# A change to a kernel

A Trainium2 kernel in Tile. Each change is traced through the code before it is run; then its result is given, and at the end why.

## The inputs

From the reference program:

~~~python
D_MODEL = 1024
BATCH = 1
SEQ = 256
DEPTH = 1
HEAD_DIM = 64
ROPE_THETA = 10000.0
EPS = 1e-6
NEG_INF = -1e30
DIL_GROUPS = ((128, 1), (512, 4), (2048, 16))
N_DIL_GROUPS = 3
DIL_HEADS_PER_GROUP = 4
DIL_HEADS = N_DIL_GROUPS * DIL_HEADS_PER_GROUP
DIL_WIDTH = DIL_HEADS * HEAD_DIM
DIL_OUT = DIL_HEADS_PER_GROUP * HEAD_DIM
DIFF_HEADS = D_MODEL // (2 * HEAD_DIM)
DIFF_QK_WIDTH = DIFF_HEADS * 2 * HEAD_DIM
DIFF_V_WIDTH = DIFF_HEADS * 2 * HEAD_DIM
DIFF_Q_BLOCK = 128
N_BRANCHES = 2
GATE_WIDTH = N_BRANCHES * D_MODEL
IN_WIDTH = 3 * DIL_WIDTH + 2 * DIFF_QK_WIDTH + DIFF_V_WIDTH + GATE_WIDTH
IN_SPLITS = (DIL_WIDTH, 2 * DIL_WIDTH, 3 * DIL_WIDTH,
             3 * DIL_WIDTH + DIFF_QK_WIDTH,
             3 * DIL_WIDTH + 2 * DIFF_QK_WIDTH,
             3 * DIL_WIDTH + 2 * DIFF_QK_WIDTH + DIFF_V_WIDTH)
PEER_HEADS = 8
PEER_N_KEYS = 128
PEER_N_EXPERTS = PEER_N_KEYS * PEER_N_KEYS
PEER_TOPK = 16
PEER_QUERY_DIM = 256
PEER_CHUNK = 128
CHUNK = 64
def setup_inputs(seed=0):
    out = dict(first_inputs(seed))
    for name, value in second_inputs(seed + 1).items():
        if name != "x":
            out[name + "_2"] = value
    return out
def setup_inputs(seed=0):
    import zlib
    import numpy as np
    out = dict(_drawn_inputs(seed))
    spreads = {}
    factors = {'norm1_g': 4.375,
     'b_gate': 6.56,
     'qn_a': 7.009,
     'kn_a': 8.0,
     'qn_b': 7.135,
     'kn_b': 8.0,
     'lam_q1': 2.89,
     'lam_q2': 8.0,
     'lam_k2': 4.349,
     'subln_g': 4.967,
     'norm2_g': 2.798,
     'hgrn_norm_2': 3.943,
     'xattn_norm_2': 7.337,
     'mem_norm_2': 3.67,
     'b_group_2': 23.988,
     'b_expert_2': 45.721,
     'final_norm_2': 8.021,
     'ffn_norm_2': 7.932}
    for name, (base, spread) in spreads.items():
        noise = np.random.default_rng([zlib.crc32(name.encode()), seed]).standard_normal(out[name].shape)
        drawn = base * np.exp(spread * noise) if base else spread * noise
        out[name] = __import__('jax').numpy.asarray(drawn.astype(out[name].dtype))
    for name, factor in factors.items():
        out[name] = (out[name] * factor).astype(out[name].dtype)
    return out
~~~

## The kernel

This version passes the check below. Parts that the changes do not touch are left out, as marked.

~~~python
import math
from contextlib import ExitStack
import numpy as np
import concourse.bass as bass
import concourse.tile as tile
from concourse import mybir
F32 = mybir.dt.float32
F32R = mybir.dt.float32r
I32 = mybir.dt.int32
U32 = mybir.dt.uint32
AF = mybir.ActivationFunctionType
OP = mybir.AluOpType
AX = mybir.AxisListType
ET = mybir.EngineType
PSUM = bass.MemoryType.PSUM
EPS = 1e-6
T = 256
D = 1024
# ... lines 19 to 38 left out
def _cols(v):
    return np.ascontiguousarray(np.asarray(v).reshape(-1, 128).T)
def _rows(v):
    return np.ascontiguousarray(np.broadcast_to(np.asarray(v).reshape(1, -1), (128, np.asarray(v).size)))
def _tok(w, n=512):
    K, N = w.shape
    j = 1024 // n
    return np.ascontiguousarray(w.reshape(K // (128 * j), j, 128, N // n, n).transpose(3, 0, 2, 1, 4)).reshape(
        N // n, K // (128 * j), 128, 1024)
def _stat(w):
    K, N = w.shape
    return np.ascontiguousarray(w.reshape(8, 128, N // 128, 128).transpose(2, 1, 0, 3)).reshape(N // 128, 128, 1024)
def pack(a):
    a = {k: np.asarray(v) for k, v in a.items()}
    r = {}
    x = a["x"][0]
    r["x"] = np.ascontiguousarray(x.reshape(2, 128, D))
    lam = np.zeros((4, 128), np.float32)
    for i, n in enumerate(("lam_q1", "lam_k1", "lam_q2", "lam_k2")):
        lam[i, :64] = a[n][0]
    src = {"c": a["c"][0], "b_ada": a["b_ada"][0], "norm1_g": a["norm1_g"][0], "norm2_g": a["norm2_g"][0],
           "subln_g": a["subln_g"][0], "mix_norm": a["mix_norm_2"][0], "xattn_norm": a["xattn_norm_2"][0],
           "mem_norm": a["mem_norm_2"][0], "ffn_norm": a["ffn_norm_2"][0], "hgrn_norm": a["hgrn_norm_2"][0],
           "conv_w": a["conv_w_2"][0], "hgrn_lb": a["hgrn_lb_2"], "lam": lam}
    r["cols"] = np.concatenate([_cols(src[n]) for n, _ in _COLS], axis=1)
    inv_freq = np.float32(1.0) / (10000.0 ** (np.arange(0, 64, 2) / 64)).astype(np.float32)
    srcr = {"qn_a": a["qn_a"][0], "kn_a": a["kn_a"][0], "qn_b": a["qn_b"][0], "kn_b": a["kn_b"][0],
            "inv_freq": inv_freq}
    r["rowsa"] = np.concatenate([_rows(srcr[n]) for n, _ in _ROWS_A], axis=1)
    r["b_gate"] = _rows(a["b_gate"][0])
    r["pos"] = np.ascontiguousarray(a["positions"][0].reshape(2, 128).T)
    r["ident"] = np.eye(128, dtype=np.float32)
    i = np.arange(T)
    dd = i[:, None] - i[None, :]
    masks = np.stack([np.abs(dd) <= 64, dd % 4 == 0, dd % 16 == 0], axis=1)
    masks = np.where(masks, 0.0, -1e30).astype(np.float32)
    r["masks"] = np.ascontiguousarray(masks.reshape(2, 128, 768))
    r["w_ada"] = np.ascontiguousarray(a["w_ada"][0].reshape(8, 128, 6, D).transpose(2, 0, 1, 3))
    r["b_g"] = _rows(a["b_ada"][0].reshape(6, D)[2])
    w = a["w_in"][0]
    qa, ka, va = w[:, 0:768], w[:, 768:1536], w[:, 1536:2304]
    qb, kb, vb = w[:, 2304:3328], w[:, 3328:4352], w[:, 4352:5376]
    gl = w[:, 5376:]
    r["w_qk"] = _tok(np.concatenate([qa, ka, qb, kb], axis=1))
    v = np.concatenate([va, vb], axis=1)
    r["w_v"] = _tok(v[:, :1536])
    r["w_v2"] = _tok(v[:, 1536:], 256)
    r["w_gl"] = _tok(gl)
    r["w_pa"] = _tok(a["w_proj_a"][0])
    r["w_pb"] = _tok(a["w_proj_b"][0])
    r["w_out"] = _tok(a["w_out"][0])
    r["w_query"] = np.ascontiguousarray(_stat(a["w_query"][0]).reshape(8, 2, 128, 1024).transpose(0, 2, 1, 3)).reshape(
        8, 128, 2048)
    r["skT"] = np.ascontiguousarray(a["sub_keys"][0].transpose(3, 0, 1, 2)).reshape(128, 8, 256)
    r["iota"] = _rows(np.arange(128, dtype=np.float32))
    r["uv"] = np.concatenate([a["expert_u"][0], a["expert_v"][0]], axis=1)
    w = a["w_in_2"][0]
    cb, cc, cx, hq, hf, hi, hg = [w[:, i * 512:(i + 1) * 512] for i in range(7)]
    r["w_zq"] = _stat(np.concatenate([hf, hq], axis=1))
    r["w_vg"] = _tok(np.concatenate([hi, hg], axis=1))
    r["w_conv"] = _stat(np.concatenate([cc, cx, cb], axis=1))
    r["w_out2"] = _tok(a["w_out_2"][0])
    s, t = np.arange(128)[:, None], np.arange(128)[None, :]
    lev = [s == t] + [((t // b) % 2 == 1) & (s // b == t // b - 1) for b in (1, 2, 4, 8, 16, 32, 64)]
    r["levels"] = np.ascontiguousarray(np.stack(lev, axis=1).astype(np.int32))
    r["mem"] = np.ascontiguousarray(a["mem_2"][0].reshape(2, 128, D))
    r["w_k"] = _stat(a["w_kv_2"][0][:, :D])
    r["w_vx"] = _tok(a["w_kv_2"][0][:, D:])
    r["w_q"] = _stat(a["w_q_2"][0])
    r["w_o"] = _tok(a["w_o_2"][0])
    wr = np.concatenate([a["w_group_2"][0], a["w_expert_2"][0]], axis=1)
    r["w_route"] = np.ascontiguousarray(wr.reshape(8, 128, 20).transpose(1, 0, 2)).reshape(128, 160)
    r["b_route"] = _rows(np.concatenate([a["b_group_2"][0], a["b_expert_2"][0]]))
    r["ffn"] = _rows(a["ffn_norm_2"][0])
    r["before"] = (s < t).astype(np.float32)
    gu = [a[n][0].reshape(8, 2, 4, 2, 128, 512).transpose(0, 2, 4, 1, 3, 5).reshape(8, 4, 128, 2048)
          for n in ("w_gate_2", "w_up_2")]
    r["w_gu"] = np.ascontiguousarray(np.stack(gu, axis=1))
    r["w_dn"] = np.ascontiguousarray(
        a["w_down_2"][0].reshape(8, 2, 4, 128, D).transpose(0, 2, 3, 1, 4)).reshape(8, 4, 128, 2048)
    r["final"] = _rows(a["final_norm_2"])
    return r
def build(tc, I, out):
    nc = tc.nc
    V, S, G, PE, SY = nc.vector, nc.scalar, nc.gpsimd, nc.tensor, nc.sync
    es = ExitStack()
    def pool(name, bufs=1, space=None, side=None):
        kw = {}
        if space is not None:
            kw["space"] = space
        if side is not None:
            kw["side"] = side
        return tc.tile_pool(name=name, bufs=bufs, **kw)
    with es:
        const = es.enter_context(pool("const"))
        st = {"behind": (), "ahead": [], "loads": 0}
        def stream(stack, raw, hi, lo, na=None):
            if na:
                st["acc"] = stack.enter_context(pool("acc", na, PSUM))
                st["aux"] = stack.enter_context(pool("aux", 8 - na, PSUM))
# ... lines 139 to 143 left out
        smp = es.enter_context(pool("small", 4))
# ... lines 145 to 158 left out
        def unit(src):
# ... lines 160 to 162 left out
            with behind():
                S.copy(hi, raw)
                V.tensor_sub(lo, raw, hi.bitcast(F32))
            return hi, lo
        def mm3(jobs, late):
            for ps, a, b, first, last in jobs:
                PE.matmul(ps, a[0], b[0], start=first, stop=False)
                PE.matmul(ps, a[late], b[1 - late], start=False, stop=False)
            for ps, a, b, first, last in jobs:
                PE.matmul(ps, a[1 - late], b[late], start=False, stop=last)
        def acc():
            return st["acc"].tile([128, 512], F32, name="acc", tag="acc")
        def aux():
            return st["aux"].tile([128, 512], F32, name="aux", tag="aux")
        def small(w, name, dt=F32, bufs=None):
            return smp.tile([128, w], dt, name=name, tag=name, bufs=bufs)
        def split_chunk(x):
            h = st["hi"].tile([128, D], F32R, name="xnh", tag="hi")
            l = st["lo"].tile([128, D], F32R, name="xnl", tag="lo")
            with behind():
                S.copy(h, x)
                return (h, l), V.tensor_sub(l, x, h.bitcast(F32))
        def tok_gen(aT, src, ks, n, use, tail=False):
            j = 1024 // n
            pss = [acc()[:, 0:n] for _ in range(2)]
            def jobs(u, w, c):
                sl = slice(c * 128, (c + 1) * 128)
                for k in range(u * j, (u + 1) * j):
                    ns = slice((k - u * j) * n, (k - u * j + 1) * n)
                    yield (pss[c], (aT[0][:, k, sl], aT[1][:, k, sl]), (w[0][:, ns], w[1][:, ns]),
                           k == 0, k == ks - 1)
            nu = ks // j
            for u in range(nu - 2 if tail else nu):
# ... lines 196 to 199 left out
                yield
            if tail:
# ... lines 202 to 205 left out
                yield
        def tok_block(aT, src, ks, n=512, tail=False):
            got = []
            for _ in tok_gen(aT, src, ks, n, got.extend, tail):
                pass
            return got
        def stat_unit(ps, w, aT):
            jobs = []
            for k in range(8):
                ks = slice(k * 128, (k + 1) * 128)
                jobs.append((ps, (w[0][:, ks], w[1][:, ks]), (aT[0][:, k, :], aT[1][:, k, :]), k == 0, k == 7))
# ... lines 217 to 221 left out
        def split(hi, lo, ps):
            S.copy(hi, ps)
            V.tensor_sub(lo, ps, hi.bitcast(F32))
        def split_evac(hl, k0, n, ps, A=None, B=None, tmp=None):
            if A is None:
                split(*[t[:, k0:k0 + n].rearrange("p a b -> p (a b)") for t in hl], ps)
                return
            for i in range(n):
                p = ps[:, i * T:(i + 1) * T]
                hi, lo = hl[0][:, k0 + i, :], hl[1][:, k0 + i, :]
                a = A[:, k0 + i:k0 + i + 1] if A.shape[-1] > 1 else A
                if B is None:
                    S.mul(hi, p, a)
                    V.scalar_tensor_tensor(lo, p, a, hi.bitcast(F32), op0=OP.mult, op1=OP.subtract)
                else:
                    b = B[:, k0 + i:k0 + i + 1]
                    S.activation(hi, p, AF.Identity, bias=b, scale=a)
                    h32 = tmp.tile([128, T], F32, name="h32", tag="h32")
                    V.tensor_scalar(h32, p, a, b, op0=OP.mult, op1=OP.add)
                    V.tensor_sub(lo, h32, hi.bitcast(F32))
        def turn(pss, x, c):
            for q, ps in enumerate(pss):
                for i in range(2):
                    k = 2 * q + i
                    PE.transpose(ps[:, i * T + c * 128:i * T + (c + 1) * 128], x[:, k * 128:(k + 1) * 128], ident)
        def to_T(hl, xs, nk, A=None, B=None, tmp=None):
            for k in range(0, nk, 2):
                ps = aux()
                for c in range(2):
                    turn([ps], xs[c][:, k * 128:], c)
                split_evac(hl, k, 2, ps, A, B, tmp)
        def rstd_of(ssq, w, n):
            ms = small(w, "ms")
            V.tensor_scalar(ms, ssq, 1.0 / n, EPS, op0=OP.mult, op1=OP.add)
            r = small(w, "rstd")
            G.tensor_tensor(r, ms, neghalf[:, 0:w], op=OP.pow)
            return r
        def norm_chunk(x, xn, gain=None):
            sq = small(2, "ssq2")
            for h in range(2):
                hs = slice(h * 512, (h + 1) * 512)
                last = S.activation(xn[:, hs], x[:, hs], AF.Square, accum_out=sq[:, h:h + 1])
            ssq = small(1, "ssq")
            V.tensor_add(ssq, sq[:, 0:1], sq[:, 1:2])
            r = rstd_of(ssq, 1, D)
            if gain is None:
                return last, V.tensor_scalar(xn, x, r, None, op0=OP.mult)
            return last, V.scalar_tensor_tensor(xn, x, r, gain, op0=OP.mult, op1=OP.mult)
        def norm(xs, tmp, name):
            xn = [tmp.tile([128, D], F32, name=f"{name}{c}") for c in range(2)]
# ... lines 272 to 274 left out
        class Turned:
            def __init__(self, xn):
                self.pss, self.xn = None, xn
            def chunk(self, x, c, gain=None):
                st["behind"] = norm_chunk(x, self.xn[c], gain)
                if self.pss is None:
                    self.pss = [aux() for _ in range(4)]
                turn(self.pss, self.xn[c], c)
            def evac(self, hl, A, B, tmp):
                for q, ps in enumerate(self.pss):
                    split_evac(hl, 2 * q, 2, ps, A, B, tmp)
        def hl_tiles(p, nk, name):
            return tuple(p.tile([128, nk, T], F32R, name=name + x, tag=name + x) for x in "hl")
        cols = const.tile([128, NCOL], F32, name="cols")
        SY.dma_start(cols, I["cols"])
        xd = dramp.tile([2, 128, D], F32, name="xd")
        kdram = dramp.tile([8, 128, T], F32, name="kdram")
        vdram = dramp.tile([2, 128, D], F32, name="vdram")
        def col(n, i=0, w=None):
            o, ww = COL[n]
            return cols[:, o + i:o + (ww if w is None else i + w)]
        ident = const.tile([128, 128], F32, name="ident")
        iota = const.tile([128, 128], F32, name="iota")
        before = const.tile([128, 128], F32, name="before")
# ... lines 299 to 302 left out
        xs = [const.tile([128, D], F32, name=f"x{c}") for c in range(2)]
# ... lines 304 to 306 left out
        def ada(v, tmp, row=None, ring="raw"):
            a = tmp.tile([128, D], F32, name="ada", tag="ada", bufs=1)
            for k in range(8):
                raw = load(I["w_ada"][v, k], ring)
                if k == 0:
                    V.tensor_scalar(a, raw, csil[:, 0:1], None, op0=OP.mult)
                else:
                    V.scalar_tensor_tensor(a, raw, csil[:, k:k + 1], a, op0=OP.mult, op1=OP.add)
                yield
            if row is not None:
                for h in range(2):
                    sl = slice(h * 512, (h + 1) * 512)
                    ps = (acc if v < 5 else aux)()
                    PE.matmul(ps, ones, a[:, sl], start=True, stop=True)
                    V.tensor_add(row[:, sl], ps, row[:, sl])
                return
            ps = (acc if v < 5 else aux)()
            for k in range(8):
                PE.matmul(ps[:, k:k + 1], a[:, k * 128:(k + 1) * 128], ones[:, 0:1], start=True, stop=True)
            V.tensor_add(mods[:, v * 8:(v + 1) * 8], ps[:, 0:8], col("b_ada", v * 8, 8))
        def gain_shift(v_sc, gname, name):
            a = const.tile([128, 8], F32, name=name)
            V.tensor_scalar(a, mods[:, v_sc * 8:(v_sc + 1) * 8], 1.0, None, op0=OP.add)
            V.tensor_mul(a, a, col(gname))
            return a
        def chain(*gs):
            for g in gs:
                yield from g
        pe_ = ExitStack()
        with ExitStack() as ph:
            stream(es, 0, 0, 0, 4)
            stream(ph, 4, 3, 3)
# ... lines 339 to 345 stand in the diff
            hT = hl_tiles(hTp, 8, "hT")
            with pool("xnp") as xnp, pool("xnt", 2) as t0, pool("rawa", 4) as xnp_a:
                SY.dma_start(ident, I["ident"])
                me = [xnp.tile([128, D], F32, name=f"mem{c}") for c in range(2)]
                for c in range(2):
                    SY.dma_start(me[c], I["mem"][c])
                for c in range(2):
                    SY.dma_start(xs[c], I["x"][c])
                mT = hl_tiles(xnp, 8, "memT")
                to_T(mT, norm(me, xnp, "mn"), 8, col("mem_norm"), None, t0)
                st["rawa"] = xnp_a
                a01 = chain(ada(1, t0, ring="rawa"), ada(0, t0, ring="rawa"))
                def key(j):
                    ps = stat_tile(I["w_k"][j], mT)
                    t = t0.tile([128, T], F32, name="kt", tag="kt")
                    S.copy(t, ps)
                    S.dma_start(kdram[j], t)
                def vals():
                    for nb in range(2):
                        def use(pss, nb=nb):
                            for c in range(2):
                                t = t0.tile([128, 512], F32, name="vtm", tag="vtm")
                                S.copy(t, pss[c])
                                S.dma_start(vdram[c, :, nb * 512:(nb + 1) * 512], t)
                        yield from tok_gen(mT, I["w_vx"][nb], 8, 512, use)
                vs = vals()
                for j in range(16):
# ... lines 373 to 375 left out
                    for _ in range(18 * (j + 1) // A_N - 18 * j // A_N):
                        next(a01, 0)
                for _ in chain(vs, a01):
                    pass
                A1 = gain_shift(1, "norm1_g", "A1")
                to_T(hT, xn, 8, A1, mods[:, 0:8], t0)
            with ExitStack() as ph3:
                b0 = ph3.enter_context(pool("b0"))
                tp = ph3.enter_context(pool("b0t", 2))
                rowsa = b0.tile([128, NROWA], F32, name="rowsa")
                pos_i = b0.tile([128, 2], I32, name="pos_i")
                masks = b0.tile([128, 2, 768], F32, name="masks")
# ... lines 388 to 392 left out
                posf = b0.tile([128, 2], F32, name="posf")
                V.tensor_copy(posf, pos_i)
                ang = b0.tile([128, 2, 32], F32, name="ang")
                for c in range(2):
                    V.tensor_scalar(ang[:, c, :], row("inv_freq"), posf[:, c:c + 1], None, op0=OP.mult)
                kk = b0.tile([128, 2, 32], F32, name="kk")
                V.tensor_scalar(kk, ang, 1.0 / (2 * math.pi), None, op0=OP.mult)
                V.tensor_scalar(kk, kk, 12582912.0, None, op0=OP.add)
                V.tensor_scalar(kk, kk, -12582912.0, None, op0=OP.add)
                c1 = 6.28125
                c2 = float(np.float32(np.round((2 * math.pi - c1) * 2 ** 20) / 2 ** 20))
                c3 = 2 * math.pi - c1 - c2
                for cc in (c1, c2, c3):
                    V.scalar_tensor_tensor(ang, kk, -cc, ang, op0=OP.mult, op1=OP.add)
                pi32 = 3.1415925
                V.tensor_scalar(ang, ang, pi32, -pi32, op0=OP.min, op1=OP.max)
                sin = b0.tile([128, 2, 32], F32, name="sin")
                cos = b0.tile([128, 2, 32], F32, name="cos")
                halfpi = b0.tile([128, 1], F32, name="halfpi")
# ... lines 412 to 414 left out
                S.activation(cos, cos, AF.Sin, bias=halfpi, scale=-1.0)
                rC = b0.tile([128, 4, 2, 64], F32, name="rC")
                rS = b0.tile([128, 4, 2, 64], F32, name="rS")
                for kd, n in enumerate(("qn_a", "kn_a", "qn_b", "kn_b")):
                    g = row(n)
                    sc = 0.125 if kd % 2 == 0 else 1.0
                    for c in range(2):
                        V.scalar_tensor_tensor(rC[:, kd, c].rearrange("p (a b) -> p a b", a=2),
                                               g.rearrange("p (a b) -> p a b", a=2), sc,
                                               cos[:, c, None, :].to_broadcast([128, 2, 32]),
                                               op0=OP.mult, op1=OP.mult)
                        V.scalar_tensor_tensor(rS[:, kd, c, 0:32], g[:, 32:64], -sc, sin[:, c, :],
                                               op0=OP.mult, op1=OP.mult)
                        V.scalar_tensor_tensor(rS[:, kd, c, 32:64], g[:, 0:32], sc, sin[:, c, :],
                                               op0=OP.mult, op1=OP.mult)
                qkT = b0.tile([128, 28, T], F32, name="qkT")
                SEG = {0: [(0, 8, 0)], 1: [(0, 4, 0), (4, 8, 1)], 2: [(0, 8, 1)], 3: [(0, 8, 2)], 4: [(0, 8, 2)],
                       5: [(0, 8, 3)], 6: [(0, 8, 3)]}
                def turn_qk(nb, c, t1):
                    pt = aux()
                    for k in range(4):
                        PE.transpose(pt[:, k * 128:(k + 1) * 128],
                                     t1[:, 2 * k:2 * k + 2].rearrange("p h e -> p (h e)"), ident)
                    S.copy(qkT[:, 4 * nb:4 * nb + 4, c * 128:(c + 1) * 128],
                           pt.rearrange("p (a b) -> p a b", a=4))
                def qk(nb, pss):
                    last = None
                    for c in range(2):
                        ps = pss[c].rearrange("p (h e) -> p h e", h=8)
                        sq = tp.tile([128, 8, 64], F32, name="sq", tag="ta")
                        ssq = small(8, "ssq8")
                        S.activation(sq, ps, AF.Square)
                        V.tensor_reduce(ssq, sq, axis=AX.X, op=OP.add)
                        r = rstd_of(ssq, 8, 64)
                        t1 = tp.tile([128, 8, 64], F32, name="t1", tag="tb")
                        t2 = tp.tile([128, 8, 64], F32, name="t2", tag="tc")
                        for h0, h1, kd in SEG[nb]:
                            n = h1 - h0
                            V.tensor_mul(t1[:, h0:h1], ps[:, h0:h1], rC[:, kd, c, None, :].to_broadcast([128, n, 64]))
                            for a in range(2):
                                V.tensor_mul(t2[:, h0:h1, a * 32:(a + 1) * 32], ps[:, h0:h1, (1 - a) * 32:(2 - a) * 32],
                                             rS[:, kd, c, None, a * 32:(a + 1) * 32].to_broadcast([128, n, 32]))
                        V.tensor_add(t1, t1, t2)
                        V.tensor_mul(t1, t1, r.unsqueeze(2).to_broadcast([128, 8, 64]))
                        if last is not None:
                            turn_qk(nb, 0, last)
                        last = t1
                        yield
                    turn_qk(nb, 1, last)
                pend = iter(())
                for nb in range(7):
                    pss = []
                    for _ in tok_gen(hT, I["w_qk"][nb], 8, 512, pss.extend):
                        next(pend, 0)
                    for _ in pend:
                        pass
                    pend = qk(nb, pss)
                SY.dma_start(masks, I["masks"].rearrange("c p f -> p c f"))
                SY.dma_start(gates[0], I["b_gate"])
                SY.dma_start(g1row, I["b_g"])
                vt = b0.tile([128, 2, 1792], F32, name="vt")
                VADA = 3
                rest = chain(ada(2, hTp, g1row), ada(4, hTp), ada(3, hTp), ada(5, hTp))
                for nb in range(4):
                    n = 512 if nb < 3 else 256
                    def use(pss, nb=nb, n=n):
                        for c in range(2):
                            S.copy(vt[:, c, nb * 512:nb * 512 + n], pss[c])
                    for u, _ in enumerate(tok_gen(hT, I["w_v"][nb] if nb < 3 else I["w_v2"][0], 8, n, use)):
# ... lines 484 to 530 stand in the diff
                pl = aux()
                PE.matmul(pl[:, 0:2], ones, lamc, start=True, stop=True)
                el = const.tile([128, 2], F32, name="el")
                S.activation(el, pl[:, 0:2], AF.Exp)
                nlam = const.tile([128, 1], F32, name="nlam")
                V.tensor_sub(nlam, el[:, 1:2], el[:, 0:1])
                lam_init = 0.8 - 0.6 * math.exp(-0.3 * 0)
                V.tensor_scalar(nlam, nlam, -lam_init, None, op0=OP.add)
                sg8 = const.tile([128, 1], F32, name="sg8")
                V.tensor_scalar(sg8, col("subln_g"), 1.0 - lam_init, None, op0=OP.mult)
                on = {}
                def diff_a(hp, c):
                    s1, s2 = aux(), aux()
                    for i in range(2):
                        h = 2 * hp + i
                        for b, s in ((0, s1), (1, s2)):
                            p0 = b * 64
                            PE.matmul(s[:, i * 256:(i + 1) * 256],
                                      qkT[p0:p0 + 64, 12 + h, c * 128:(c + 1) * 128],
                                      qkT[p0:p0 + 64, 20 + h, :], start=True, stop=True)
                    nm = small(4, "nm4")
                    z = small(4, "z4")
                    p = {}
                    for b, s in ((0, s1), (1, s2)):
                        V.tensor_reduce(nm[:, 2 * b:2 * b + 2], s.rearrange("p (a b) -> p a b", a=2),
                                        axis=AX.X, op=OP.max, negate=True)
                        p[b] = tp.tile([128, 512], F32, name="pd", tag=("ta", "tb")[b])
                        for i in range(2):
                            S.activation(p[b][:, i * 256:(i + 1) * 256], s[:, i * 256:(i + 1) * 256], AF.Exp,
                                         bias=nm[:, 2 * b + i:2 * b + i + 1],
                                         accum_out=z[:, 2 * b + i:2 * b + i + 1])
                    rz = small(4, "rz4")
                    V.reciprocal(rz, z)
                    f = small(2, "f")
                    V.scalar_tensor_tensor(f, z[:, 0:2], nlam, rz[:, 2:4], op0=OP.mult, op1=OP.mult)
                    a = tp.tile([128, 512], F32, name="a", tag="a")
                    for i in range(2):
                        sl = slice(i * 256, (i + 1) * 256)
                        V.scalar_tensor_tensor(a[:, sl], p[1][:, sl], f[:, i:i + 1], p[0][:, sl],
                                               op0=OP.mult, op1=OP.add)
                    return a, rz
                def diff_b(hp, c, a, rz):
                    pt = aux()
                    for i in range(4):
                        PE.transpose(pt[:, i * 128:(i + 1) * 128], a[:, i * 128:(i + 1) * 128], ident)
                    aT = tp.tile([128, 512], F32, name="aT", tag="pT")
                    S.copy(aT, pt)
                    po = aux()
                    for i in range(2):
                        h = 2 * hp + i
                        for sc in range(2):
                            PE.matmul(po[:, i * 128:(i + 1) * 128],
                                      aT[:, i * 256 + sc * 128:i * 256 + (sc + 1) * 128],
                                      vt[:, sc, 768 + h * 128:768 + (h + 1) * 128], start=sc == 0, stop=sc == 1)
                    sq = tp.tile([128, 256], F32, name="osq", tag="tc")
                    ssq = small(2, "ssqo")
                    for i in range(2):
                        sl = slice(i * 128, (i + 1) * 128)
                        S.activation(sq[:, sl], po[:, sl], AF.Square, scale=rz[:, i:i + 1],
                                     accum_out=ssq[:, i:i + 1])
                    r = rstd_of(ssq, 2, 128)
                    V.tensor_mul(r, r, rz[:, 0:2])
                    o = tp.tile([128, 256], F32, name="o", tag=f"o{c}")
                    for i in range(2):
                        sl = slice(i * 128, (i + 1) * 128)
                        V.tensor_scalar(o[:, sl], po[:, sl], r[:, i:i + 1], None, op0=OP.mult)
                    on[c] = o
                    if c == 1:
                        ps = aux()
                        for i in range(2):
# ... lines 601 to 617 stand in the diff
                        def use(pss, nb=nb):
                            ns = slice(nb * 512, (nb + 1) * 512)
                            for c in (1, 0):
                                sl = gates[c][:, ns]
                                V.tensor_add(sl, pss[c], gates[0][:, ns])
                                S.activation(sl, sl, AF.Sigmoid)
                        yield from tok_gen(hT, I["w_gl"][nb], 8, 512, use)
                attn = attention()
                cols_ = gate_cols()
                live = True
                while live:
                    live = next(attn, 0) is None
                    for _ in range(GL_STEP):
                        live |= next(cols_, 0) is None
                    for _ in range(ADA_STEP):
                        live |= next(rest, 0) is None
            ph2.close()
            rows_a = pe_.enter_context(pool("rowsa_", ROWS_A, side="right"))
            wq = [rows_a.tile([128, 2 * D], F32, name="uv", tag="uv") for h in range(8)]
            st["ahead"], st["loads"] = [(wq[h], I["w_query"][h]) for h in range(8)], 1
            mxp = ph.enter_context(pool("mix"))
            tp = ph.enter_context(pool("mixt", 2))
            mixed = [mxp.tile([128, D], F32, name=f"mixed{c}") for c in range(2)]
            for nb in range(2):
                sl = slice(nb * 512, (nb + 1) * 512)
                pa = tok_block(oaT, I["w_pa"][nb], 2)
                for c in range(2):
                    V.tensor_mul(mixed[c][:, sl], pa[c], gates[c][:, sl])
                pb = tok_block(obT, I["w_pb"][nb], 8)
                for c in range(2):
                    t = tp.tile([128, 512], F32, name="mt", tag="ta")
                    V.tensor_mul(t, pb[c], gates[c][:, 1024 + nb * 512:1024 + (nb + 1) * 512])
                    V.tensor_add(mixed[c][:, sl], mixed[c][:, sl], t)
            mT = hl_tiles(mxp, 8, "mT")
            to_T(mT, mixed, 8, tmp=tp)
            h2 = [pe_.enter_context(pool(f"h2{c}", side="right")).tile([128, D], F32, name=f"h2{c}") for c in range(2)]
            A2 = gain_shift(4, "norm2_g", "A2")
            def row(cs, new=acc):
                pss = [new() for _ in range(2)]
                for j in range(8):
                    PE.matmul(pss[j // 4][:, j % 4 * 128:(j % 4 + 1) * 128], cs[:, j:j + 1].to_broadcast([128, 128]),
                              ident, start=True, stop=True)
                return pss
            def row_copy(dst, pss):
                for h in range(2):
                    S.copy(dst[:, h * 512:(h + 1) * 512], pss[h])
            sq = [small(2, f"ssqh2{c}", bufs=1) for c in range(2)]
            def add_res(c, po, nb):
                sl = slice(nb * 512, (nb + 1) * 512)
                t = tp.tile([128, 512], F32, name="mt2", tag="ta")
                V.tensor_mul(t, po, g1row[:, sl])
                V.tensor_add(xs[c][:, sl], t, xs[c][:, sl])
                return S.activation(h2[c][:, sl], xs[c][:, sl], AF.Square, accum_out=sq[c][:, nb:nb + 1])
            for c, po in enumerate(tok_block(mT, I["w_out"][0], 8)):
                add_res(c, po, 0)
            pe_.enter_context(tc.manual_schedule(engines={ET.PE, ET.DVE, ET.Activation, ET.Pool}))
            po = tok_block(mT, I["w_out"][1], 8, tail=True)
# ... lines 675 to 677 left out
            for c in range(2):
                add_res(c, po[c], 1)
                if c == 0:
                    A2r = row(A2)
                ssq = small(1, "ssq")
                V.tensor_add(ssq, sq[c][:, 0:1], sq[c][:, 1:2])
                V.tensor_scalar(h2[c], xs[c], rstd_of(ssq, 1, D), None, op0=OP.mult)
        with pe_ as ph:
# ... lines 686 to 688 left out
            def pair(tag):
                t = xp.tile([128, 2, D], F32, name="x" + tag, tag="x" + tag)
# ... lines 691 to 693 left out
            g2row = pp.tile([128, D], F32, name="g2row")
# ... lines 695 to 705 left out
            rz = tkp.tile([128, 2, 8], F32, name="rz")
# ... lines 707 to 711 left out
            def turn_h2(c):
                pss = [aux() for _ in range(2)]
                for k in range(8):
                    PE.transpose(pss[k // 4][:, k % 4 * 128:(k % 4 + 1) * 128], h2[c][:, k * 128:(k + 1) * 128], ident)
                return pss
            def evac_h2(c, pss):
                cs = slice(c * 128, (c + 1) * 128)
                for k in range(8):
                    p, a, b = pss[k // 4][:, k % 4 * 128:(k % 4 + 1) * 128], A2[:, k:k + 1], mods[:, 24 + k:25 + k]
                    if k < 4:
                        S.activation(h2T[:, k, cs], p, AF.Identity, bias=b, scale=a)
                    else:
                        V.tensor_scalar(h2T[:, k, cs], p, a, b, op0=OP.mult, op1=OP.add)
            def query(h, c0, n):
                cs, w = slice(c0 * 128, (c0 + n) * 128), n * 128
                ps = aux()
# ... lines 728 to 732 left out
                yield
                qh = tkt.tile([128, 512], F32, name="qh", tag="qh", bufs=1)
                S.copy(qh[:, 0:2 * w], ps[:, 0:2 * w])
                ps = aux()
# ... lines 737 to 741 left out
                yield
                S.copy(sc_all[:, h, c0:c0 + n].rearrange("p c f -> p (c f)"), ps[:, 0:2 * w])
            def top16(src, val, idx):
                V.max(val[:, 0:8], src)
                V.max_index(idx[:, 0:8], val[:, 0:8], src)
                yield
                V.match_replace(src, val[:, 0:8], src, -3e38)
                V.max(val[:, 8:16], src)
                yield
                V.max_index(idx[:, 8:16], val[:, 8:16], src)
                yield
            fetched = {}
            def select(h, c):
                for half in range(2):
                    o = half * 128
                    yield from top16(sc_all[:, h, c, o:o + 128], vv[:, c, h, half], vi[:, c, h, half])
                cand = tkt.tile([128, 16, 16], F32, name="cand", tag="cand")
                V.tensor_add(cand, vv[:, c, h, 0].unsqueeze(2).to_broadcast([128, 16, 16]),
                             vv[:, c, h, 1, None, :].to_broadcast([128, 16, 16]))
                yield
                yield from top16(cand.rearrange("p a b -> p (a b)"), tv[:, c, h], ti[:, c, h])
# ... lines 763 to 765 left out
                nm = small(1, "nmg")
                V.tensor_scalar(nm, tv[:, c, h, 0:1], -1.0, None, op0=OP.mult)
                z = small(1, "zg")
                S.activation(gx[:, c, h], tv[:, c, h], AF.Exp, bias=nm, accum_out=z)
# ... lines 770 to 773 left out
                yield
                eq = tkt.tile([128, 2, 16, 16], F32, name="eq", tag="eq", bufs=1)
                V.tensor_tensor(eq.rearrange("p h s i -> p (h s) i"),
                                ab.rearrange("p h s -> p (h s)").unsqueeze(2).to_broadcast([128, 32, 16]),
                                iota[:, None, 0:16].to_broadcast([128, 32, 16]), op=OP.is_equal)
                yield
                V.tensor_mul(eq, eq, iv[:, :, None, :].to_broadcast([128, 2, 16, 16]))
                yield
                e12 = tkt.tile([128, 2, 16], F32, name="e12", tag="e12")
                V.tensor_reduce(e12, eq, axis=AX.X, op=OP.add)
                V.scalar_tensor_tensor(ei[:, c, h], e12[:, 0], 128.0, e12[:, 1], op0=OP.mult, op1=OP.add)
                V.reciprocal(rz[:, c, h:h + 1], z)
                yield
# ... lines 787 to 789 left out
            turns = [p for p, n in ((0, 6), (1, 4), (0, 6), (1, 2), (0, 4), (1, 1), (0, 2), (1, 5)) for _ in range(n)]
            def fetch():
# ... lines 792 to 796 left out
                t = (rows_a if p else rows_b).tile([128, 2 * D], F32, name="uv", tag="uv")
                G.indirect_dma_start(out=t, out_offset=None, in_=I["uv"],
                                     in_offset=bass.IndirectOffsetOnAxis(ap=ei[:, c, h, k:k + 1], axis=0))
# ... lines 800 to 803 left out
            def products(h, c, k):
                junk = tkt.tile([128, D], F32, name="junk", tag="junk", bufs=1)
                V.tensor_tensor_reduce(junk, fetched[h, c, k][:, 0:D], h2[c], scale=1.0, scalar=0.0, op0=OP.mult,
                                       op1=OP.add, accum_out=dots[:, c, h, k:k + 1])
            def gelu(h, c, k0, n):
                a = small(n, "ga")
                S.activation(a, dots[:, c, h, k0:k0 + n], AF.Gelu)
                return a
            def weights(h, c, k0, n, a):
                ks = slice(k0, k0 + n)
                V.scalar_tensor_tensor(wts[:, c, h, ks], a, rz[:, c, h:h + 1], gx[:, c, h, ks],
                                       op0=OP.mult, op1=OP.mult)
            def sums(h, c, k):
                t = fetched.pop((h, c, k))[:, D:]
                w = wts[:, c, h, k:k + 1]
                if k % 4 == 3 and (h, c) != (7, 1):
                    if c in first_v:
                        V.scalar_tensor_tensor(part[c], t, w, part[c], op0=OP.mult, op1=OP.add)
                    else:
                        V.tensor_scalar(part[c], t, w, None, op0=OP.mult)
                    first_v.add(c)
                    return
                dg = et.tile([128, 128], F32, name="dg", tag="dg")
                S.mul(dg, ident, w)
# ... lines 828 to 830 left out
                first.add(c)
            def step(g, n):
                for _ in range(n):
# ... lines 834 to 855 left out
            for _ in select(0, 0):
                pass
            for _ in range(7):
# ... lines 859 to 864 left out
            for _ in range(3):
# ... lines 866 to 872 left out
            def close(c):
                sq = small(2, "ssqcl")
                for i in range(2):
# ... lines 876 to 878 left out
                    S.activation(part[c][:, hs], xs[c][:, hs], AF.Square, accum_out=sq[:, i:i + 1])
                ssq = small(1, "ssq")
                V.tensor_add(ssq, sq[:, 0:1], sq[:, 1:2])
                V.tensor_scalar(part[c], xs[c], rstd_of(ssq, 1, D), None, op0=OP.mult)
            def choices():
                for g in groups[1:]:
                    n = 0
                    for _ in select(*g):
                        n += 1
                        yield
                    for _ in range(16 - n):
                        yield
# ... lines 891 to 896 left out
            for n in range(0, len(todo), 2):
# ... lines 898 to 903 left out
                if pend is not None:
# ... lines 905 to 907 left out
                    for _ in range(3 if i in (4, 7, 10, 13) else 2):
# ... lines 909 to 911 left out
                    if i == 20:
                        g2r = row(mods[:, 40:48], aux)
# ... lines 914 to 925 left out
            tt.pss = [aux() for _ in range(4)]
            for c in range(2):
                turn(tt.pss, part[c], c)
        with ExitStack() as ph:
# ... lines 930 to 932 left out
            vx = kvp.tile([128, 2, D], F32, name="vx")
# ... lines 934 to 938 left out
            yT = hl_tiles(mp, 8, "yT")
            hT = hl_tiles(mp, 8, "hT2")
            tp = mx_.enter_context(pool("mixt2", 2))
            tt.evac(hT, col("mix_norm"), None, tp)
# ... lines 943 to 947 left out
            mxl = small(4, "mxl")
            V.tensor_max(mxl, lbc[:, 0:4], lbc[:, 4:8])
            e01 = small(8, "e01")
            for i in range(2):
                V.tensor_sub(e01[:, 4 * i:4 * i + 4], lbc[:, 4 * i:4 * i + 4], mxl)
            S.activation(e01, e01, AF.Exp)
# ... lines 954 to 956 left out
            V.reciprocal(lb, lb)
            V.tensor_mul(lb, lb, e01[:, 0:4])
            V.tensor_scalar(omlb, lb, -1.0, 1.0, op0=OP.mult, op1=OP.add)
# ... lines 960 to 963 left out
            for h in range(4):
                ps = stat_tile(I["w_zq"][h], hT)
                S.activation(P[:, h], ps, AF.Sigmoid)
                V.tensor_scalar(P[:, h], P[:, h], omlb[:, h:h + 1], lb[:, h:h + 1], op0=OP.mult, op1=OP.add)
                S.activation(k4[:, h], ps, AF.Sigmoid, scale=-1.0)
                V.tensor_scalar(k4[:, h], k4[:, h], omlb[:, h:h + 1], None, op0=OP.mult)
            S.activation(P.rearrange("p a b -> p (a b)"), P.rearrange("p a b -> p (a b)"), AF.Ln)
            G.memset(R, 0.0)
            for h in range(4):
                ps = stat_tile(I["w_zq"][4 + h], hT)
                S.copy(q4[:, h], ps)
            vt = gp.tile([128, 2, 512], F32, name="vt2")
# ... lines 976 to 1018 left out
            for c in range(2):
                sg = tp.tile([128, 512], F32, name="sg", tag="sg")
                S.activation(sg, pss[c], AF.Silu)
                po = aux()
# ... lines 1023 to 1075 left out
            tp = ph.enter_context(pool("xatt", 2))
# ... lines 1077 to 1081 left out
            sc = 1.0 / 16.0
            for h in range(4):
# ... lines 1084 to 1086 left out
                pT = tp.tile([128, 2, T], F32, name="pTx", tag="pTx")
                pb = aux()
                for c in range(2):
# ... lines 1090 to 1093 left out
                    nm = small(1, "nmx")
# ... lines 1095 to 1104 left out
                po = aux()
# ... lines 1106 to 1118 left out
            def logits(tt, c):
# ... lines 1120 to 1122 left out
                for q, ps in enumerate(tt.pss):
                    last = S.copy(hT[:, 2 * q:2 * q + 2, cs], ps.rearrange("p (a t) -> p a t", a=2)[:, :, cs])
# ... lines 1125 to 1131 left out
                hl, last = split_chunk(tt.xn[1])
# ... lines 1133 to 1137 left out
        with ExitStack() as ph:
# ... lines 1139 to 1142 left out
            tp = ph.enter_context(pool("moet", 2))
# ... lines 1144 to 1341 left out
            o = [tp.tile([128, D], F32, name="of", tag="of") for c in range(2)]
            ssq = [small(1, f"ssqf{c}") for c in range(2)]
            S.activation(o[0], xs[0], AF.Square, accum_out=ssq[0])
            V.tensor_tensor_reduce(o[1], xs[1], xs[1], scale=1.0, scalar=0.0, op0=OP.mult, op1=OP.add,
                                   accum_out=ssq[1])
# ... lines 1347 to 1364 left out
~~~

## The check

Each version is built for the chip and then run in the instruction-level simulator with its race detector on. The run must end, and the outputs must be finite and agree with the reference within bounds. A version can fail by a data race, a semaphore race, a deadlock, NaN or inf, wrong values, a read of memory that it has not written, or a refusal by the build. The simulator fills memory that was never written with NaN and refuses most reads of bytes that still belong to an earlier tile. Tile gives a tile its slot at its first write; tiles of one tag take their slots in the order in which the code first writes them, while other ready work may be reordered; a deadlock over slots is found when the kernel is built.

## Change 1, to the kernel above

~~~diff
--- before.py
+++ after.py
@@ -339,7 +339,7 @@
             b1 = ph.enter_context(pool("b1"))
             g1row = b1.tile([128, D], F32, name="g1row")
             oaT = hl_tiles(b1, 2, "oaT")
-            obT = hl_tiles(b1, 8, "obT")
+            obT = []
             gates = [b1.tile([128, 2048], F32, name=f"gates{c}") for c in range(2)]
             ph2 = ph.enter_context(ExitStack())
             hTp = ph2.enter_context(pool("hTp"))
@@ -484,47 +484,65 @@
                         next(pend, 0)
                         if (nb * 4 + u) % 3 < VADA:
                             next(rest, 0)
-                oa = [b0.tile([128, 256], F32, name=f"oa{c}") for c in range(2)]
-                def dil_a(j, c):
-                    s01, s2 = aux(), aux()
-                    for g in range(3):
-                        h = g * 4 + j
-                        p0 = (h % 2) * 64
-                        o = s01[:, g * 256:(g + 1) * 256] if g < 2 else s2[:, 0:256]
-                        PE.matmul(o, qkT[p0:p0 + 64, h // 2, c * 128:(c + 1) * 128],
-                                  qkT[p0:p0 + 64, 6 + h // 2, :], start=True, stop=True)
-                    sm = tp.tile([128, 768], F32, name="sm", tag="sm")
-                    mx = small(2, "mx")
-                    V.tensor_tensor_reduce(sm[:, 0:512], s01, masks[:, c, 0:512], scale=1.0, scalar=-3e38,
-                                           op0=OP.add, op1=OP.max, accum_out=mx[:, 0:1])
-                    V.tensor_tensor_reduce(sm[:, 512:768], s2[:, 0:256], masks[:, c, 512:768], scale=1.0,
-                                           scalar=-3e38, op0=OP.add, op1=OP.max, accum_out=mx[:, 1:2])
-                    nm = small(1, "nm")
-                    V.tensor_reduce(nm, mx, axis=AX.X, op=OP.max, negate=True)
-                    z = small(1, "z")
-                    S.activation(sm, sm, AF.Exp, bias=nm, accum_out=z)
-                    rz = small(1, "rz")
-                    V.reciprocal(rz, z)
-                    return sm, rz
-                def dil_b(j, c, sm, rz):
-                    pT = tp.tile([128, 6, 128], F32, name="pT", tag="pT")
-                    for q in range(2):
-                        pt = aux()
-                        n = 4 if q == 0 else 2
-                        for i in range(n):
-                            b = q * 4 + i
-                            PE.transpose(pt[:, i * 128:(i + 1) * 128], sm[:, b * 128:(b + 1) * 128], ident)
-                        (S.copy if q == 0 else V.tensor_copy)(
-                            pT[:, q * 4:q * 4 + n].rearrange("p a b -> p (a b)"), pt[:, 0:n * 128])
+                pTd = []
+                def dil_a(jp, c):
+                    ss = [aux() for _ in range(3)]
+                    for g0, g1 in ((0, 2), (1, 0), (2, 1)):
+                        for i, g in ((0, g0), (1, g1)):
+                            h, p0 = g * 4 + 2 * jp + i, i * 64
+                            o = ss[i][:, g * 256:(g + 1) * 256] if g < 2 else ss[2][:, i * 256:(i + 1) * 256]
+                            PE.matmul(o, qkT[p0:p0 + 64, h // 2, c * 128:(c + 1) * 128],
+                                      qkT[p0:p0 + 64, 6 + h // 2, :], start=True, stop=True)
+                    sms, rzs = [], []
+                    for i in range(2):
+                        sm = tp.tile([128, 768], F32, name="sm", tag=f"sm{i}")
+                        mx = small(2, "mx")
+                        V.tensor_tensor_reduce(sm[:, 0:512], ss[i], masks[:, c, 0:512], scale=1.0, scalar=-3e38,
+                                               op0=OP.add, op1=OP.max, accum_out=mx[:, 0:1])
+                        V.tensor_tensor_reduce(sm[:, 512:768], ss[2][:, i * 256:(i + 1) * 256], masks[:, c, 512:768],
+                                               scale=1.0, scalar=-3e38, op0=OP.add, op1=OP.max, accum_out=mx[:, 1:2])
+                        nm = small(1, "nm")
+                        V.tensor_reduce(nm, mx, axis=AX.X, op=OP.max, negate=True)
+                        z = small(1, "z")
+                        S.activation(sm, sm, AF.Exp, bias=nm, accum_out=z)
+                        rz = small(1, f"rz{c}{i}")
+                        V.reciprocal(rz, z)
+                        sms.append(sm)
+                        rzs.append(rz)
+                    return sms, rzs
+                rzd = {}
+                def dil_b(jp, c, sms, rzs):
+                    if c == 0:
+                        pTd[:] = [b1.tile([128, 8, T], F32, name=f"pTd{i}", tag="obT" + "hl"[i]) for i in range(2)]
+                    rzd[c] = rzs
+                    for i in range(2):
+                        for q in range(2):
+                            pt = aux()
+                            n = 4 if q == 0 else 2
+                            for k in range(n):
+                                b = q * 4 + k
+                                PE.transpose(pt[:, k * 128:(k + 1) * 128], sms[i][:, b * 128:(b + 1) * 128], ident)
+                            (S.copy if q == 0 else V.tensor_copy)(
+                                pTd[i][:, q * 4:q * 4 + n, c * 128:(c + 1) * 128],
+                                pt[:, 0:n * 128].rearrange("p (a b) -> p a b", a=n))
+                    if c == 0:
+                        return
+                    ps = aux()
+                    for c_ in range(2):
+                        for i in range(2):
+                            PE.matmul(ps[i * 64:(i + 1) * 64, c_ * 128:(c_ + 1) * 128],
+                                      rzd[c_][i].to_broadcast([128, 64]), ident, start=True, stop=True)
+                    rzr = tp.tile([128, T], F32, name="rzr", tag="ta")
+                    S.copy(rzr, ps[:, 0:T])
                     po = aux()
                     for b in range(6):
-                        g, sc = b // 2, b % 2
-                        h = g * 4 + j
-                        PE.matmul(po[:, 0:64], pT[:, b, :], vt[:, sc, h * 64:(h + 1) * 64],
-                                  start=b == 0, stop=b == 5)
-                    V.tensor_scalar(oa[c][:, j * 64:(j + 1) * 64], po[:, 0:64], rz, None, op0=OP.mult)
-                    if (j, c) == (3, 1):
-                        to_T(oaT, oa, 2, tmp=tp)
+                        for i in range(2):
+                            h = b // 2 * 4 + 2 * jp + i
+                            PE.matmul(po[i * 64:(i + 1) * 64, 0:T], vt[:, b % 2, h * 64:(h + 1) * 64], pTd[i][:, b],
+                                      start=b == 0, stop=b == 5)
+                    o = tp.tile([128, T], F32, name="od", tag="tb")
+                    V.tensor_mul(o, po[:, 0:T], rzr)
+                    split(oaT[0][:, jp], oaT[1][:, jp], o)
                 lamc = const.tile([128, 2], F32, name="lamc")
                 V.tensor_mul(lamc, col("lam").rearrange("p (a b) -> p a b", a=2)[:, :, 0],
                              col("lam").rearrange("p (a b) -> p a b", a=2)[:, :, 1])
@@ -601,17 +619,19 @@
                             for c_ in range(2):
                                 PE.transpose(ps[:, i * T + c_ * 128:i * T + (c_ + 1) * 128],
                                              on[c_][:, i * 128:(i + 1) * 128], ident)
+                        if hp == 0:
+                            obT.extend(hl_tiles(b1, 8, "obT"))
                         split_evac(obT, 2 * hp, 2, ps, sg8, None, tp)
                 def attention():
                     last = None
-                    for kind in (0, 1):
-                        for i in range(4):
-                            for c in range(2):
-                                st_ = (dil_a, diff_a)[kind](i, c)
-                                if last is not None:
-                                    (dil_b, diff_b)[last[0]](*last[1:])
-                                last = (kind, i, c, *st_)
-                                yield
+                    for kind, i, c in [(kd, i, c) for kd in range(2) for i in range(2 + 2 * kd) for c in range(2)]:
+                        st_ = (dil_a, diff_a)[kind](i, c)
+                        if kind == 0:
+                            yield
+                        if last is not None:
+                            (dil_b, diff_b)[last[0]](*last[1:])
+                        last = (kind, i, c, *st_)
+                        yield
                     diff_b(*last[1:])
                 def gate_cols():
                     for nb in range(4):
~~~

### Trace

1. The diff, hunk by hunk.
- Hunk 1: `obT` becomes an empty list. The tags `obTh` and `obTl` in pool `b1` (bufs 1) are no longer claimed here.
- Hunk 2, `dil_a(jp, c)`: handles two heads. It takes three `aux` banks `ss[0..2]` and issues six score matmuls in pairs. New SBUF tags are `sm0`, `sm1` in `tp` and `rz00`..`rz11` in `smp`. `oa` is removed.
- Hunk 2, `dil_b`: `pTd[0..1]` are F32 [128,8,256] on tags `obTh`/`obTl`. It adds broadcast matmuls of `rz` into `ps`, `rzr` on tag `ta`, a transposed PV product in `po`, `od` on tag `tb`, and `split` into `oaT[:, jp]`.
- Hunk 3: the real `obT` tiles are created at `hp == 0`, on the same tags.
- Hunk 4: kind 0 runs i = 0..1 with an extra `yield`; kind 1 runs i = 0..3.

2. Indices of the score matmuls. `h, p0 = g * 4 + 2 * jp + i, i * 64`. Since `g*4 + 2*jp` is even, `h % 2 == i`, so `p0` matches the old `(h % 2) * 64`. For jp=1, g=2, i=1: h=11, q chunk 5, k chunk 11, partitions 64..127. That lies inside the 12 chunks of qa/ka. Head i=0 visits g = 0,1,2 and head i=1 visits g = 2,0,1, so all six (i,g) pairs are written once.

3. Destinations in issue order, for any (jp,c):
- M1: i=0, g=0, rows 0..63, to `ss[0][:, 0:256]`
- M2: i=1, g=2, rows 64..127, to `ss[2][:, 256:512]`
- M3: i=0, g=1, rows 0..63, to `ss[0][:, 256:512]`
- M4: i=1, g=0, rows 64..127, to `ss[1][:, 0:256]`
- M5: i=0, g=2, rows 0..63, to `ss[2][:, 0:256]`
- M6: i=1, g=1, rows 64..127, to `ss[1][:, 256:512]`

`ss[0]` is written only from row tile 0 and `ss[1]` only from row tile 64. `ss[2]` is one [128,512] fp32 tile, one 2 KiB bank. M2 (row tile 64) and M5 (row tile 0) both write it, each over all 128 partitions. In the old code one head gave one `p0`, so `s01` and `s2` each saw a single row tile. In `diff_a`, `for b, s in ((0, s1), (1, s2))` gives each row tile its own bank.

4. Can M2 and M5 be in the bank together? The Trainium skill, "PSUM — Partial Sum Buffer", states that different row tiles cannot access one bank at the same time and that software must synchronise them. It also reports two such writes into one bank and quadrant raising a collision error. Disjoint columns do not separate accesses within a bank and quadrant.
- Tile gives two TensorE instructions queue order only. No wait stands between M2 and M5.
- M3 (rows 0..63, `ss[0]`) and M4 (rows 64..127, `ss[1]`) are issued between them in the code.
- The Trainium skill, "TensorE: Matmul & The Clock Gate", states that matmuls start and end in program order and that those on different row groups overlap. M4 shares M2's rows, so it streams after M2, and M5 starts no earlier than M4. In the written order a collision on the chip is therefore unlikely.
- That separation is indirect. It is not a semaphore, and no printed line keeps M3 and M4 between M2 and M5. No `manual_schedule` is printed before this block; the printed one is entered after the first `w_out` block. Ready work may be reordered, for instance with M1, M3 issued first while only some banks are free.
- M4 needs the `ss[1]` slot. With four `aux` banks shared with the transposes of `dil_b`, that slot can arrive late, which leaves M2 and M5 both ready and adjacent.
- The pair in `ss[2]` is two row-tile writes to one bank with queue order alone between them. This first happens at (jp,c) = (0,0).

5. `start=True` in shared banks. M3 clears the bits of `ss[0]` after M1, but each matmul is a whole group and the data stays. In `po`, the two groups interleave: i=0 writes partitions 0..63, i=1 writes 64..127. The zero region is bank times written quadrants, so `start=b == 0` of i=1 clears quadrants 2 and 3 only. Both use K=128 rows, so these are column tiles, which may share a bank. The `ps` matmuls are likewise single groups with full rows.

6. Values of the PV product. `pTd[i][:, b, c*128:...]` holds the transpose of `sms[i][:, b*128:(b+1)*128]`, with b = 2g + key chunk. `vt[:, b % 2, h*64:...]` with `h = b // 2 * 4 + 2*jp + i` takes key chunk b%2 and group b//2. The output is [64 features, 256 tokens] at partition i*64 of chunk jp, feature (2jp+i)*64, the layout `to_T(oaT, oa, 2)` produced. `ps[m, c_*128+n]` equals the sum over k of rz[k]·ident[k,n], which is rz[n]. `rzr` therefore carries the right per-token factor for each head. The broadcast stationary operand is in SBUF, fp32, with partitions from dim 0. `pTd[i][:, 6:8]` is never written and never read, as b stops at 5.

7. `pTd` slots. Order: a(0,0); a(0,1), b(0,0); a(1,0), b(0,1); a(1,1), b(1,0); diff_a(0,0), b(1,1); diff_a(0,1), diff_b(0,0). b(1,0) writes a new `pTd` on a one-slot tag. The old one's last reader is the PV loop of b(0,1), issued earlier, so the wait ends. `obT` is first written in diff_b(0,1), after b(1,1) read the last `pTd`. Both are 8 KiB per partition. `obT` is filled before `tok_block(obT, ...)`.

8. SBUF tags with two slots. `sm0`: a(1,0) writes the third tile and needs the first released, which b(0,0) does earlier. Tag `ta` around diff_a(0,0): `pd`(0,0), then `rzr`, then `pd`(0,1). The third needs `pd`(0,0) or `rzr` released; the reader of `pd`(0,0), `a`, sits inside diff_a(0,0). `tb` with `od` follows the same pattern. `rz{c}{i}` has four slots and two uses each. No cycle forms.

9. `aux` has 8 − 4 = 4 banks. `dil_a` holds three, and each is released by DVE reduces that depend on the matmuls, the loaded `masks` and free `mx` and `sm` slots. `dil_b` takes six in sequence, each freed by its own copy. `split` reads `o` from SBUF, which is legal for both engines.

10. Space. Tag `sm` (2×3 KiB) becomes `sm0`+`sm1` (12 KiB), +6 KiB. `oa` goes, −2 KiB. `pT` is now sized by `aT`, 2×2 KiB against 2×3 KiB, −2 KiB. The net is about +2 KiB, and the full total cannot be formed from the printed lines.

11. Weighing. Indices, accumulation bits, tag lifetimes and slot order all close. The open fault is `ss[2]`, written by M2 from rows 64..127 and M5 from rows 0..63 with no wait between them. The pairing `((0, 2), (1, 0), (2, 1))` spaces them by two matmuls, which leaves a real chance that they count as separated. Nothing printed enforces that spacing. An overflow from +2 KiB ranks lower. The forecast is a PSUM bank conflict at the first `dil_a`.

Verdict before the run: it fails with a data race (chance of passing: 40 in 100).

### Result

The version failed with a data race.

~~~text
PsumBankConflict: PSUM bank conflict (core 0): PE WRITE(aux_2194) and the earlier PE WRITE(aux_2194) both use PSUM bank 6, partitions 0-31, and nothing orders them: the earlier instruction is PE instruction #969 and engine PE is only synchronized with PE instructions through #967. PSUM collision: two Tensor Engine matmuls from different row tiles (stationary operands at SBUF partitions 64 and 0, tiling mode 64x128) write the same PSUM bank quadrant (partitions 0-127 and 0-127) without ordering. The PE array runs different row tiles of one tiling mode concurrently; on trn2 this is NRT error 1004 (PSUM_COLLISION) at 4 or more fp32 columns per matmul and silently wrong sums at 1-2 columns.
Prior Instruction I-2196 :  PE Matmult wait:S[DVE_49]>=298 out=[dt.float32@aux_2194_set+256:[[512, 128], [1, 256]]] in=[dt.float32@qkT_823_set+461568:[[7168, 64], [1, 256]], dt.float32@qkT_823_set+460032:[[7168, 64], [1, 128]]] start_tensor_calc=True stop_tensor_calc=True tile_size=(64, 128) tile_position=(64, 0) 
Current Instruction I-2199 :  PE Matmult out=[dt.float32@aux_2194_set:[[512, 128], [1, 256]]] in=[dt.float32@qkT_823_set+2816:[[7168, 64], [1, 256]], dt.float32@qkT_823_set+1280:[[7168, 64], [1, 128]]] start_tensor_calc=True stop_tensor_calc=True tile_size=(64, 128) tile_position=(0, 0)  update:S[PE_49]+=2
~~~

## Trying a fix

Step 4 found this fault. `aux_2194` is `ss[2]`: I-2196 is M2 at +256, tile position (64, 0), and I-2199 is M5 at +0, position (0, 0). A repair must give each row tile its own bank, as `diff_a` does; queue order alone cannot suffice.

~~~diff
--- before.py
+++ after.py
@@ -487,9 +487,9 @@
                 pTd = []
                 def dil_a(jp, c):
-                    ss = [aux() for _ in range(3)]
+                    ss = [aux() for _ in range(4)]
                     for g0, g1 in ((0, 2), (1, 0), (2, 1)):
                         for i, g in ((0, g0), (1, g1)):
                             h, p0 = g * 4 + 2 * jp + i, i * 64
-                            o = ss[i][:, g * 256:(g + 1) * 256] if g < 2 else ss[2][:, i * 256:(i + 1) * 256]
+                            o = ss[i][:, g * 256:(g + 1) * 256] if g < 2 else ss[2 + i][:, 0:256]
                             PE.matmul(o, qkT[p0:p0 + 64, h // 2, c * 128:(c + 1) * 128],
                                       qkT[p0:p0 + 64, 6 + h // 2, :], start=True, stop=True)
@@ -500,5 +500,5 @@
                         V.tensor_tensor_reduce(sm[:, 0:512], ss[i], masks[:, c, 0:512], scale=1.0, scalar=-3e38,
                                                op0=OP.add, op1=OP.max, accum_out=mx[:, 0:1])
-                        V.tensor_tensor_reduce(sm[:, 512:768], ss[2][:, i * 256:(i + 1) * 256], masks[:, c, 512:768],
+                        V.tensor_tensor_reduce(sm[:, 512:768], ss[2 + i][:, 0:256], masks[:, c, 512:768],
                                                scale=1.0, scalar=-3e38, op0=OP.add, op1=OP.max, accum_out=mx[:, 1:2])
                         nm = small(1, "nm")
~~~

`ss[0]` and `ss[2]` now take only rows 0..63, `ss[1]` and `ss[3]` only rows 64..127. Reuse of a bank waits for its last reader. All four `aux` banks are taken at once, but the mask reduces free them and need the loaded `masks`, `mx` slots released by earlier reduces, and `sm0` and `sm1` slots released by an earlier `dil_b`, so no cycle forms. SBUF is unchanged. The remaining risk is a fault in the column-tiled `po` or the `pTd` and `obT` handover that this conflict hid. Chance of passing: 86 in 100.

The patched version passed the check.

Separate banks are not the only repair, as the try's "must" has it: a wait that orders M5 after M2 would also meet the rule. The run confirms that one bank per row tile ends the conflict and that holding all four `aux` banks brings no deadlock. It does not show the behaviour on a chip, where the patched version was not run. The patch cures the fault: within one call of `dil_a`, no bank takes scores from two row tiles. It gives up the spare fourth bank while `dil_a` holds its scores; the head pairing stays. `diff_a` needs no mending.

## Why change 1 failed

Different row tiles may not use one PSUM bank together, and software must order them. The rule stands in the message and in the Trainium skill, "PSUM — Partial Sum Buffer". Before the change, `h = g * 4 + j` gave all three matmuls of a call one `p0`. On a chip an overlap raises error 1004; whether the two matmuls written between the pair prevent it is not settled (not run).

The trace in hindsight. Steps 3 and 4 decided it: they name the pair M2 and M5 in `ss[2]`.

Step 11 is off in "at the first `dil_a`", following step 4's "first happens at (jp,c) = (0,0)". That call has h = 8 and 9 in group 2, so chunks 4 and 10. The message's offsets give chunks 5 and 11 with c = 0, so (1,0), the third call. Why the first two calls went unreported is not shown.

Step 4's late `ss[1]` slot making the pair adjacent was a guess that the message does not confirm. The result settles step 11's doubt: the spacing did not count as order. Step 10's space doubt closes, as the kernel built. Step 9 is loose: `dil_b` takes six `aux` tiles only at c = 1 and four at c = 0, and `V.tensor_mul`, not a copy, is the last reader of `po`. The patched version passed, so the index, accumulation and slot findings of steps 5 to 8 hold in the run, and the check found no second fault behind the first.

To carry over. When a change brings together matmuls of fewer than 128 rows whose operands start at different partitions, list for each PSUM tile the start partitions of all its writers' operands. Writes from two row tiles of one tiling mode that meet in one bank and one quadrant of partitions need a wait, an explicit drain or separate tiles; disjoint columns or other matmuls written between them are not an ordering.
